# A change to a kernel

A Trainium2 kernel in Tile. Each change is traced through the code before it is run; then its result is given, and at the end why.

## The inputs

From the reference program:

~~~python
D_MODEL = 1024
BATCH = 1
SEQ = 512
DEPTH = 2
DEC_BATCH = 8
DEC_SEQ = 16
PAST_LEN = 512
CHUNK = 64
QBLOCK = 128
N_BRANCH = 4
BRANCH_W = D_MODEL // N_BRANCH
CONV_W = BRANCH_W
CONV_K = 3
DIFF_HEADS = 4
DIFF_DH = BRANCH_W // (2 * DIFF_HEADS)
DIFF_VD = 2 * DIFF_DH
DIFF_QK = DIFF_HEADS * 2 * DIFF_DH
DIFF_V = DIFF_HEADS * DIFF_VD
FOX_HEADS = 4
FOX_DH = BRANCH_W // FOX_HEADS
FOX_QKV = FOX_HEADS * FOX_DH
POOL_WINDOWS = (2, 4, 8, 16)
POOL_GROUPS = 4
POOL_W = BRANCH_W
POOL_GC = POOL_W // POOL_GROUPS
POOL_HIST = 15
D_FF = ((8 * D_MODEL + 3 * 256 - 1) // (3 * 256)) * 256
IN_SPLITS = (CONV_W, CONV_W, CONV_W, DIFF_QK, DIFF_QK, DIFF_V, FOX_QKV, FOX_QKV, FOX_QKV, FOX_HEADS, POOL_W)
N_IN = 3 * CONV_W + 2 * DIFF_QK + DIFF_V + 3 * FOX_QKV + FOX_HEADS + POOL_W
NEG_INF = -1e30
kernel_name = 'hybrid_streaming_encoder_step'
_drawn_inputs = setup_inputs
def setup_inputs(seed: int = 0) -> dict:
    key = jax.random.key(seed)
    ks = jax.random.split(key, 24)
    nrm = jax.random.normal
    f32 = jnp.float32
    return {
        'x_prompt': nrm(ks[0], (BATCH, SEQ, D_MODEL), f32),
        'x_sample': nrm(ks[1], (DEC_BATCH, DEC_SEQ, D_MODEL), f32),
        'cache_diff_k': nrm(ks[2], (DEPTH, DEC_BATCH, PAST_LEN, DIFF_HEADS, 2, DIFF_DH), f32),
        'cache_diff_v': nrm(ks[3], (DEPTH, DEC_BATCH, PAST_LEN, DIFF_HEADS, DIFF_VD), f32),
        'cache_fox_k': nrm(ks[4], (DEPTH, DEC_BATCH, PAST_LEN, FOX_HEADS, FOX_DH), f32),
        'cache_fox_v': nrm(ks[5], (DEPTH, DEC_BATCH, PAST_LEN, FOX_HEADS, FOX_DH), f32),
        'cache_fox_lf': jax.nn.log_sigmoid(3.0 + nrm(ks[6], (DEPTH, DEC_BATCH, PAST_LEN, FOX_HEADS), f32)),
        'state_conv': nrm(ks[7], (DEPTH, DEC_BATCH, CONV_K - 1, CONV_W), f32),
        'state_pool': nrm(ks[8], (DEPTH, DEC_BATCH, POOL_HIST, POOL_W), f32),
        'g_norm': 1.0 + 0.05 * nrm(ks[9], (DEPTH, 4, D_MODEL), f32),
        'w_in': nrm(ks[10], (DEPTH, D_MODEL, N_IN), f32) * D_MODEL ** -0.5,
        'b_forget': jnp.linspace(1.0, 4.0, FOX_HEADS, dtype=f32)[None] + 0.1 * nrm(ks[11], (DEPTH, FOX_HEADS), f32),
        'conv_w': nrm(ks[12], (DEPTH, CONV_K, CONV_W), f32) * CONV_K ** -0.5,
        'lambda_qk': 0.1 * nrm(ks[13], (DEPTH, 4, DIFF_DH), f32),
        'diff_subln': 1.0 + 0.05 * nrm(ks[14], (DEPTH, DIFF_VD), f32),
        'pool_w': nrm(ks[15], (DEPTH, POOL_GROUPS, POOL_GC, POOL_GC), f32) * POOL_GC ** -0.5,
        'pool_scale': 1.0 + 0.05 * nrm(ks[16], (DEPTH, POOL_W), f32),
        'w_branch': nrm(ks[17], (DEPTH, N_BRANCH, BRANCH_W, D_MODEL), f32) * BRANCH_W ** -0.5,
        'w_gate': nrm(ks[18], (DEPTH, N_BRANCH, D_MODEL, D_MODEL), f32) * D_MODEL ** -0.5,
        'b_gate': 0.01 * nrm(ks[19], (DEPTH, N_BRANCH, D_MODEL), f32),
        'w_out': nrm(ks[20], (DEPTH, D_MODEL, D_MODEL), f32) * D_MODEL ** -0.5,
        'w_ffn_in': nrm(ks[21], (DEPTH, D_MODEL, 2 * D_FF), f32) * D_MODEL ** -0.5,
        'w_ffn_out': nrm(ks[22], (DEPTH, D_FF, D_MODEL), f32) * D_FF ** -0.5,
    }
def setup_inputs(seed=0):
    import zlib
    import numpy as np
    out = dict(_drawn_inputs(seed))
    spreads = {}
    factors = {'lambda_qk': 2.732, 'b_gate': 8.0}
    for name, (base, spread) in spreads.items():
        noise = np.random.default_rng([zlib.crc32(name.encode()), seed]).standard_normal(out[name].shape)
        drawn = base * np.exp(spread * noise) if base else spread * noise
        out[name] = __import__('jax').numpy.asarray(drawn.astype(out[name].dtype))
    for name, factor in factors.items():
        out[name] = (out[name] * factor).astype(out[name].dtype)
    return out
~~~

## The kernel

This version passes the check below. Parts that the changes do not touch are left out, as marked.

~~~python
import math
from collections import deque
from contextlib import ExitStack
import concourse.bass as bass
import concourse.tile as tile
from concourse import mybir
from concourse._compat import with_exitstack
F32 = mybir.dt.float32
F32R = mybir.dt.float32r
AF = mybir.ActivationFunctionType
ALU = mybir.AluOpType
AX = mybir.AxisListType
L = 2
D = 1024
T = 640
TP = 512
NS = 8
TD = 16
PAST = 512
KEYS = PAST + TD
DFF = 2816
NJ = DFF // 128
HT = T // 2
CUT = 384
NEG = -1e30
BIG = 3.0e38
NSLOT = 33
ORDER = [0, 1, 2, 3, "v", 4, 5, 6, 7, 9, 10, 8, 11, 12, 13, 14, 15]
PACE = [2.2] * 16 + [1.8] * 16 + [1.8] + [3.6] * 8 + [5] * 9
# ... lines 30 to 35 stand in the diff
C_D = C_ID + 128
C_DD = C_D + 512
C_CM = C_DD + KEYS
C_R = C_CM + 384
C_BD = C_R + 64
C_BF = C_BD + 16
C_QS = C_BF + 8
C_IW = C_QS + 2
C_IV = C_IW + 2
C_CV = C_IV + 32
C_SL = C_CV + 2
C_END = C_SL + 2
M_BG, M_CW, M_PS, M_SL, M_BFG, M_LQ, M_END = 0, 32, 38, 40, 104, 108, 236
@with_exitstack
def encoder_step(ctx: ExitStack, tc: tile.TileContext, I, O):
    nc = tc.nc
    V, A, G, PE, SP = nc.vector, nc.scalar, nc.gpsimd, nc.tensor, nc.sync
    cpool = ctx.enter_context(tc.tile_pool(name="const", bufs=1))
    hpool = ctx.enter_context(tc.tile_pool(name="big", bufs=1))
    spool = ctx.enter_context(tc.tile_pool(name="slots", bufs=1))
    wpool = ctx.enter_context(tc.tile_pool(name="weights", bufs=2))
# ... lines 57 to 69 left out
    def alloc(dt=F32):
        i = free_slots.pop(0)
        low[0] = min(low[0], len(free_slots))
        t = spool.tile([128, T], dt, tag=f"s{i}", name=nm("s"))
        slot_of[id(t)] = (i, t)
        return t
    def free(*ts):
        for t in ts:
            i, _ = slot_of.pop(id(t))
            free_slots.append(i)
    def stat(n, tag):
        return tpool.tile([128, n], F32, tag=tag, name=nm(tag))
    def psD():
        return psd.tile([128, 2, 512], F32, tag="D", name=nm("D"))
    def psS():
        return pss.tile([128, 512], F32, tag="S", name=nm("S"))
    def psT():
        return pst.tile([128, 512], F32, tag="T", name=nm("T"))
    def psO():
        return pso.tile([128, 512], F32, tag="O", name=nm("O"))
    def f32(ap):
        return ap.bitcast(F32)
    def copy(out, in_, scale=1.0):
        A.activation(out=out, in_=in_, func=AF.Copy, scale=scale)
    def sub(out, a, b):
        V.tensor_tensor(out=out, in0=a, in1=b, op=ALU.subtract)
    def split(hi, lo, src, scale=None):
        if scale is None:
            copy(hi, src)
            sub(lo, src, f32(hi))
        else:
            copy(hi, src, scale)
            V.scalar_tensor_tensor(out=lo, in0=src, scalar=scale, in1=f32(hi), op0=ALU.mult, op1=ALU.subtract)
    late = deque()
    credit = [0.0]
    def defer(fn, cost):
        late.append((fn, cost))
    def drain(budget):
        credit[0] = min(credit[0] + budget, budget)
        while late and credit[0] > 0.0:
            fn, cost = late.popleft()
            credit[0] -= cost
            fn()
    def defer_split(hi, lo, src, done=None):
        def low():
            sub(lo, src, f32(hi))
            if done:
                done()
        defer(lambda: copy(hi, src), 0.4)
# ... lines 119 to 121 left out
    def after(delay, fn):
        uid[0] += 1
        timers.append((now[0] + delay, uid[0], fn))
        timers.sort(key=lambda x: x[:2])
# ... lines 126 to 129 left out
    def step_late():
        if late:
            late.popleft()[0]()
        elif timers:
# ... lines 134 to 138 left out
    def need(cond):
        while not cond():
            assert step_late()
    cst = I["consts"]
    def const(name, off, n, rows=128):
        t = cpool.tile([128, n], F32, tag=name, name=name)
        SP.dma_start(out=t[:rows], in_=cst[:rows, off:off + n])
        return t
    def late_consts():
        s = alloc()
        SP.dma_start(out=s[:, :384], in_=cst[:, C_CM:C_CM + 384])
        def fin():
            copy(cm, s[:, :384])
            copy(identr, ident)
            free(s)
        after(4.0, fin)
    xs = [dpool.tile([5, 128, D], F32, tag=f"xs{i}", name=f"xs{i}") for i in range(3)]
    xsrc = [I["x"], xs[0], xs[1], xs[2]]
    fsc = dpool.tile([4, T], F32, tag="fsc", name="fsc")
    chunks = []
    for l in range(L):
        for c in ORDER:
            if c == "v":
                chunks += [((k, l, i), I["w_v"][l, g, i], 1032, "n") for g, k in enumerate(("vd", "vf")) for i in range(2)]
# ... lines 163 to 168 stand in the diff
                        chunks.append((("g", l, ph, b, f), I["w_gate"][l, min(ph, 1), b, f], 1024, "n"))
                    if b == bs[0] and f > 0:
                        n = 256 * len(bs)
                        chunks.append((("b", l, ph, f - 1), I["w_branch"][l, min(ph, 1), f - 1, :, 256 * bs[0]:256 * bs[0] + n], n, "n"))
        for h, c in ((0, 0), (0, 1), (1, 0), (0, 2), (1, 1), (1, 2), (0, 3), (1, 3)):
            chunks.append((("o", l, h, c), I["w_out"][l, h, c], 1024, "nx"[h]))
        for j in range(NJ):
            if j < J0 or j % 2 == 0:
# ... lines 177 to 183 stand in the diff
            chunks.append((("fo", l, 1, c), I["w_fo"][l, 1, c], 1024, "x" if c >= 7 else "n"))
# ... lines 185 to 195 stand in the diff
    lpos = {i: n for n, i in enumerate(loads)}
    raw_t, hl_t = {}, {}
    ptr = {"dma": 0, "split": 0}
    ext = {}
    def w_dma(upto):
        while ptr["dma"] <= min(upto, len(loads) - 1):
            i = loads[ptr["dma"]]
            _, src, n, _ = chunks[i]
            t = wpool.tile([128, 1032], F32, tag="raw", name=nm("raw"))
            SP.dma_start(out=t[:, :n], in_=src)
            raw_t[i] = t
            ptr["dma"] += 1
    def w_done(i):
        raw_t.pop(i)
        w_dma(lpos[i] + 2)
    low_part = []
    def flush(E=V):
        while low_part:
            lo, raw, hi, done = low_part.pop(0)
            E.tensor_tensor(out=lo, in0=raw, in1=hi, op=ALU.subtract)
            if done:
                done()
    def w_split(upto):
        while ptr["split"] <= min(upto, len(subs) - 1):
# ... lines 220 to 227 stand in the diff
                w_dma(lpos[i])
                src = raw_t[i][:, off:off + n]
                done = (lambda i=i: w_done(i)) if end else None
            if kind == "x":
                ext[key[0]](key, raw_t[i])
                flush()
                w_done(i)
            else:
                hi = wpool.tile([128, 516], F32R, tag="whi", bufs=4, name=nm("whi"))
                lo = wpool.tile([128, 516], F32R, tag="wlo", bufs=4, name=nm("wlo"))
                copy(hi[:, :n], src)
                low_part.append((lo[:, :n], src, f32(hi[:, :n]), done))
                hl_t[j] = (hi, lo)
            ptr["split"] += 1
    def w_ahead(key, p, n=2):
        j = sidx[key, p]
        while n > 0 and j + 1 < len(subs):
            j += 1
            if subs[j][5] != "x":
                n -= 1
        w_split(j)
    def w_sub(key, p=0, ahead=2):
        j = sidx[key, p]
        w_split(j)
        flush()
        w = hl_t.pop(j)
        if ahead:
            w_ahead(key, p, ahead)
        return w
    gbc = I["g_norm"]
    def load_g(l, i):
        ts = []
        for h in range(2):
            t = alloc()
            SP.dma_start(out=t[:, :512], in_=gbc[l, i, h * 512:(h + 1) * 512].partition_broadcast(128))
            ts.append(t)
        return ts
    def load_x(src, t):
        ts = []
        for h in range(2):
            s = alloc()
            SP.dma_start(out=s[:, :512], in_=src[t, :, h * 512:(h + 1) * 512])
            ts.append(s)
        return ts
    def rstd_of(ssum, n, out):
        G.tensor_tensor(out=out, in0=ssum, in1=mhalf[:, :n], op=ALU.pow)
    def norm1(xh, gs):
        st = stat(2, "st")
        jk = alloc()
        for h in range(2):
            A.activation(out=jk[:, :512], in_=xh[h][:, :512], func=AF.Square, scale=1.0 / 32.0, accum_out=st[:, h:h + 1])
        free(jk)
        ms = stat(1, "ms")
        V.tensor_scalar(out=ms, in0=st[:, 0:1], scalar1=st[:, 1:2], scalar2=EPS, op0=ALU.add, op1=ALU.add)
# ... lines 282 to 284 left out
        for h in range(2):
            s = alloc()
            V.scalar_tensor_tensor(out=s[:, :512], in0=xh[h][:, :512], scalar=r, in1=gs[h][:, :512], op0=ALU.mult, op1=ALU.mult)
# ... lines 288 to 300 left out
    def dense_k(Dt, w, kk, x, k, halves, start, stop, cut=HT):
        whv, wlv = (t[:, kk * 128:(kk + 1) * 128] for t in w)
        xh, xl = x
        for pi, (a, b) in enumerate(((whv, xh), (whv, xl), (wlv, xh))):
            for h in halves:
                c0, c1 = (0, cut) if h == 0 else (cut, T)
                PE.matmul(Dt[:, h, :c1 - c0], a, b[:, k, c0:c1], start=(start and pi == 0), stop=(stop and pi == 2))
# ... lines 308 to 312 left out
    def dense_steps(Dt, key, x):
        for k in range(8):
            if k % 4 == 0:
                w = w_sub(key, k // 4)
            dense_k(Dt, w, k % 4, x, k, (0, 1), k == 0, k == 7)
            if k < 7:
                yield 0.5
    def ab_start(keys, x, hooks, evac_fn):
        w = []
        Ds = [psD(), psD()]
        for i in range(2):
            w.append([w_sub(keys[i], p, 0) for p in range(2)])
            if i == 0:
                w_split(sidx[keys[1], 1])
# ... lines 327 to 334 left out
    def v2(t):
        return t.rearrange("p (a b) -> p a b", a=2)
# ... lines 337 to 339 left out
    x_first = [load_x(I["x"], t) for t in range(2)]
# ... lines 341 to 343 left out
    G.memset(mhalf, -0.5)
    one1 = cpool.tile([128, 1], F32, tag="one1", name="one1")
    G.memset(one1, 1.0)
    x_first.append(load_x(I["x"], 2))
    def vtile(i):
        return hpool.tile([128, 512], F32, tag=f"V{i}", name=nm("V"))
    w_dma(0)
    x_first.append(load_x(I["x"], 3))
    w_dma(1)
    x_first.append(load_x(I["x"], 4))
    tabD = const("tabD", C_D, 512)
    tabDD = const("tabDD", C_DD, KEYS)
    identr = cpool.tile([128, 128], F32R, tag="identr", name="identr")
    cm = cpool.tile([128, 384], F32R, tag="cm", name="cm")
    summ = const("summ", C_R, 64)
    sm = const("small", C_BD, C_END - C_BD)
    def smv(off, n):
# ... lines 361 to 366 stand in the diff
            return stat(c, "m"), stat(c, "nm"), stat(c, "z"), stat(c, "rz")
        def blocks(ps, p, nb):
            for j in range(nb):
                PE.transpose(ps[:, j * 128:(j + 1) * 128], p[:, j * 128:(j + 1) * 128], ident)
        def finish_tok(o, kidx, t):
            ps = psT()
            for c in range(2):
                PE.transpose(ps[:, c * 128:(c + 1) * 128], o[:, c * 128:(c + 1) * 128], ident)
            pv = ps[:, :256].rearrange("p (c n) -> p c n", c=2)
            split(S.Ohi[:, kidx:kidx + 2, t * 128:(t + 1) * 128], S.Olo[:, kidx:kidx + 2, t * 128:(t + 1) * 128], pv)
        def diff_norm(o, n, t0, rows=128):
            g = n // 64
            box = {}
            ov = o[:rows, :n].rearrange("p (h e) -> p h e", h=g)
            def one():
                sq = alloc()
                V.tensor_tensor(out=sq[:rows, :n], in0=o[:rows, :n], in1=o[:rows, :n], op=ALU.mult)
                s4 = stat(g, "s4")
                V.tensor_reduce(out=s4[:rows], in_=sq[:rows, :n].rearrange("p (h e) -> p h e", h=g), axis=AX.X, op=ALU.add)
                free(sq)
                m4 = stat(g, "m4")
                V.tensor_scalar(out=m4[:rows], in0=s4[:rows], scalar1=1.0 / 64.0, scalar2=EPS, op0=ALU.mult, op1=ALU.add)
                r4 = stat(g, "r4")
                G.tensor_tensor(out=r4[:rows], in0=m4[:rows], in1=mhalf[:rows, :g], op=ALU.pow)
# ... lines 391 to 394 left out
            after(t0, one)
            after(t0 + 1.5, two)
        def ready(kidx):
            S.ready[kidx] = S.ready.get(kidx, 0) + 1
        def finish_prompt(kidx, norm):
# ... lines 400 to 412 left out
            for t in range(4):
                after(t0 + 0.75 * t, lambda t=t: turned(t))
        class Unit:
            def load(u):
                pass
            def prep(u):
                pass
            def fin(u):
                pass
            def soft(u):
                pass
# ... lines 424 to 427 left out
        class DiffPrompt(Unit):
            def __init__(u, i, h):
                u.i, u.h = i, h
            def scores(u):
# ... lines 432 to 443 left out
                for c in range(2):
                    V.tensor_tensor_reduce(out=u.p[c][:, :nk], in0=pss_[c][:, :nk], in1=tabD[:, 512 - nk:512], op0=ALU.add, op1=ALU.max,
                                           scale=1.0, scalar=-BIG, accum_out=m[:, c:c + 1])
# ... lines 447 to 489 left out
        class FoxPrompt(Unit):
# ... lines 491 to 497 left out
            def scores(u):
# ... lines 499 to 501 left out
                m, nmx, _, _ = softmax_stats(1)
# ... lines 503 to 505 left out
                lo = n - 256
# ... lines 507 to 510 left out
                V.tensor_tensor_reduce(out=u.p[:, :nk], in0=ps[:, :nk], in1=S.nfk[h][:, :nk], op0=ALU.add, op1=ALU.max,
                                       scale=1.0, scalar=-BIG, accum_out=m)
# ... lines 513 to 560 left out
        def prep_k(kraw, ksmp, b):
            out = []
            for f in range(2):
                raw, hi, lo = kraw[f], alloc(F32R), alloc(F32R)
# ... lines 565 to 571 left out
        def split_v(vs):
            out = []
            for t in vs:
                hi, lo = alloc(F32R), alloc(F32R)
# ... lines 576 to 654 left out
        class DiffDecode(Decode):
# ... lines 656 to 668 left out
            def scores(u):
                pss_ = [psS(), psS()]
                for f in range(2):
                    hi, lo = u.kk[f]
# ... lines 673 to 750 left out
        def put(n, piece, fn, first=False):
# ... lines 752 to 783 left out
    def layer(l, Htag, Otag, hT, first_units):
        S = Layer()
        S.late = None
        S.pd = {}
        last = l == L - 1
        sml = cpool.tile([128, M_END], F32, tag="sml", name=nm("sml"))
        SP.dma_start(out=sml, in_=I["small"][l])
        hist = alloc()
        SP.dma_start(out=hist[:, :272], in_=I["hist"][l])
        lam_init = 0.8 - 0.6 * math.exp(-0.3 * l)
        S.Ohi, S.Olo = big(Otag + "h"), big(Otag + "l")
        hi, lo = hT
        Vt = [vtile(t) for t in range(5)]
        S.V = Vt
        lfx = cpool.tile([128, 5, 4], F32, tag="lfx", name=nm("lfx"))
        hb = cpool.tile([128, 32], F32, tag="hb", name=nm("hb"))
        S.hb = hb
        S.sml = sml
# ... lines 802 to 830 left out
        def ev_ac(Dt, f):
# ... lines 832 to 840 left out
            part = {}
# ... lines 842 to 846 left out
            def add(i):
                o = 2 - i
                w = part[i]
                G.tensor_tensor(out=y[:, o:640], in0=y[:, o:640], in1=w[:, o:640], op=ALU.add)
                free(w)
# ... lines 852 to 868 left out
        def ev_pu(Dt, f):
# ... lines 870 to 885 left out
            def double():
                cur, w = st["cur"], st["w"]
                dst = st["spare"] or pair()
# ... lines 889 to 913 left out
            def parts(i):
# ... lines 915 to 933 left out
        def pool_mm(f):
            dh, dl = S.pd.pop(f)
            wh, wl = S.pw[:, f * 128:(f + 1) * 128], S.pw[:, 256 + f * 128:256 + (f + 1) * 128]
            for h in range(2):
# ... lines 938 to 940 left out
                split(S.Ohi[:, 6 + f, h * HT:(h + 1) * HT], S.Olo[:, 6 + f, h * HT:(h + 1) * HT], ps[:, :HT],
                      scale=sml[:, M_PS + f:M_PS + f + 1])
# ... lines 943 to 953 left out
        def ev_qk(Dt, f, kind):
            raw = alloc()
            scale = 1.0
            if kind[1] == "q":
                scale = smv(C_QS + f, 1) if kind == "dq" else 0.125
# ... lines 959 to 962 left out
            dst = S.__dict__.setdefault(kind, {})
# ... lines 964 to 973 left out
            def stack(key, rows, n, last):
                t = alloc(F32R)
                for i, (which, r) in enumerate(rows):
                    src = f32(hl[which][r:r + n, :512])
# ... lines 978 to 1000 left out
        def evac_in(c, Dt):
            if c in evac:
                fn, f = evac[c]
                fn(Dt, f)
            else:
                kind = {1: "dq", 2: "dk", 6: "fq", 7: "fk"}[c // 2]
                ev_qk(Dt, c % 2, kind)
        def v_unit(key, grp):
            o, tt, d0, d1 = psO(), psT(), psD(), psD()
            acc = [o[:, :258], tt[:, :258], d0[:, 0, :258], d1[:, 0, :258], d1[:, 1, :258]]
            for c in range(4):
                wh, wl = (w.rearrange("p (k n) -> p k n", k=2) for w in w_sub((key, l, c // 2), c % 2))
                for kk in range(2):
                    k = 2 * c + kk
                    for t in range(5):
                        xh, xl = hi[:, k, t * 128:(t + 1) * 128], lo[:, k, t * 128:(t + 1) * 128]
# ... lines 1017 to 1020 left out
            for t in range(5):
# ... lines 1022 to 1024 left out
                dst = O["dv" if grp == 0 else "fv"][l, t * 128:(t + 1) * 128]
                after(1.0 + t, lambda t=t, dst=dst: SP.dma_start(out=dst, in_=Vt[t][:, 256 * grp:256 * grp + 256]))
            yield
        def forget():
# ... lines 1029 to 1031 left out
            a, e, s, s2, p = (w[:, i * n:(i + 1) * n] for i in range(5))
# ... lines 1033 to 1059 left out
        def foxd_setup():
# ... lines 1061 to 1073 left out
            def parts():
# ... lines 1075 to 1092 left out
        S.foxd_setup = foxd_setup
        S.fsc = fsc
        S.nfk = {}
        def unit_in(c):
            Dt = psD()
            yield from dense_steps(Dt, ("in", l, c), hT)
            evac_in(c, Dt)
            yield
        def p0():
# ... lines 1102 to 1104 left out
            for c in ORDER[2:7]:
                if c == "v":
                    yield from v_unit("vd", 0)
                    yield from v_unit("vf", 1)
                    forget()
                else:
                    yield from unit_in(c)
        def p1a():
            for c in ORDER[7:]:
                yield from unit_in(c)
                if c == ORDER[7]:
                    S.vslot, S.vslot2 = alloc(F32R), alloc(F32R)
                    split(S.vslot[:, :512], S.vslot2[:, :512], Vt[4])
# ... lines 1118 to 1120 left out
        S.merged = []
        S.ready = {}
        S.att = None
        def demand(kidx):
            while S.ready.get(kidx, 0) < 2:
                if S.ready.get(kidx, 0) < 2 and not step_late():
                    next(S.att)
        def gates(ph):
            bs = PHASES[ph]
            brs = [(0, 3, 1, 2)[2 * min(ph, 1) + b] for b in bs]
            def branch(f, tg):
                wb = [w[:, :256 * len(bs)].rearrange("p (b k c) -> p b k c", k=2, c=128) for w in w_sub(("b", l, ph, f))]
                for b, br in enumerate(brs):
                    if br in (1, 2):
                        demand(2 * br)
                    Dt = psD()
                    c = 0
                    for k in range(2):
                        for w, x in ((wb[0], S.Ohi), (wb[0], S.Olo), (wb[1], S.Ohi)):
                            for h in range(2):
                                PE.matmul(Dt[:, h, :HT], w[:, b, k, :], x[:, 2 * br + k, h * HT:(h + 1) * HT], start=(c == 0), stop=(c == 5))
                            c += 1
                    flush()
                    V.scalar_tensor_tensor(out=v2(tg[b]), in0=v2(tg[b]), scalar=1.0, in1=Dt[:, :, :HT], op0=ALU.add, op1=ALU.mult)
                def gather():
                    acc = mp.get(f)
                    for t in tg:
                        if acc is None:
                            acc = mp[f] = t
                        else:
                            V.tensor_tensor(out=acc, in0=acc, in1=t, op=ALU.add)
                            free(t)
                def emit():
                    mh, ml = alloc(F32R), alloc(F32R)
                    split(mh, ml, mp[f], scale=0.5)
                    free(mp.pop(f))
                    S.merged.append((mh, ml))
# ... lines 1158 to 1163 stand in the diff
                for b, br in zip(bs, brs):
                    Dt = psD()
                    yield from dense_steps(Dt, ("g", l, ph, b, f), hT)
                    t = alloc()
                    A.activation(out=v2(t), in_=Dt[:, :, :HT], func=AF.Tanh, scale=0.5, bias=hb[:, 8 * br + f:8 * br + f + 1])
                    tg.append(t)
                    yield
# ... lines 1171 to 1180 stand in the diff
                w = w or 0.5
                flush()
                tick(w)
                drain((1.3 if S.att is None else 0.8) * w)
                cr += w
                while S.att is not None and cr > 0.0:
                    c = next(S.att, None)
                    if c is None:
                        S.att = None
                    else:
                        cr -= c
        first_units(evac_in)
        drive(p0())
        S.att = attention(l, S)
# ... lines 1195 to 1201 stand in the diff
            def accs(h):
                a, b = psD(), psD()
                return [psO(), psT(), b[:, 0, :], a[:, 0, :], (a, b)[h][:, 1, :]]
            def mm(ps, t, k, w, first, last):
                ah, al = lhs(k, t)
                wh, wl = w
                for pi, (a, b) in enumerate(((ah, wh), (ah, wl), (al, wh))):
                    PE.matmul(ps, a, b, start=(first and pi == 0), stop=(last and pi == 2))
            gs = load_g(l, gi)
            acc = accs(0)
            for n, k in enumerate(order):
                ahead(n)
                w = w_sub((key, l, 0, k // 2), k % 2)
# ... lines 1215 to 1219 left out
            for t in range(5):
                V.tensor_tensor(out=mix[t], in0=acc[t], in1=gs[0][:, :512], op=ALU.mult)
                A.activation(out=jk[:, :512], in_=acc[t], func=AF.Square, scale=1.0 / 32.0, accum_out=st0[:, t:t + 1])
            free(jk, gs[0])
            acc = accs(1)
            for c in h1_chunks:
                for kk in range(2):
                    w = w_sub((key, l, 1, c), kk)
                    for t in range(5):
                        mm(acc[t], t, 2 * c + kk, [v[:, :512] for v in w], c == 0 and kk == 0, False)
                    rel(key, 2 * c + kk)
            nx = nxt["first"]
            if nx:
                w_split(sidx[nx[0], 1])
# ... lines 1234 to 1238 left out
            def scaled(t):
                s1 = stat(1, "s1")
                jk, y = alloc(), alloc()
                A.activation(out=jk[:, :512], in_=acc[t], func=AF.Square, scale=1.0 / 32.0, accum_out=s1)
                V.tensor_tensor(out=y[:, :512], in0=acc[t], in1=gs[1][:, :512], op=ALU.mult)
                free(jk)
                ms = stat(1, "ms")
                V.tensor_scalar(out=ms, in0=s1, scalar1=st0[:, t:t + 1], scalar2=EPS, op0=ALU.add, op1=ALU.add)
# ... lines 1247 to 1249 left out
            def update(t):
                x = xt[t]
                y, r = ys.pop(t)
                for h, m in enumerate((mix[t], y[:, :512])):
# ... lines 1254 to 1280 left out
            free(gs[1])
# ... lines 1282 to 1284 left out
            def start(evac_fn):
# ... lines 1286 to 1288 left out
                ab_start(nx, (nxt["hi"], nxt["lo"]), ({2: mid}, {6: lambda: turned(4)}), evac_fn)
# ... lines 1290 to 1292 left out
        def rel(key, k):
            for t in rel_map.pop((key, k), ()):
# ... lines 1295 to 1299 left out
        S.win = {}
        def ext_o(key, raw):
            c = key[3]
            split(whh[:, 2 * c:2 * c + 2, 0:512], whl[:, 2 * c:2 * c + 2, 0:512], raw[:, :1024].rearrange("p (k n) -> p k n", k=2))
            for k in (2 * c, 2 * c + 1):
                S.win[k] = (whh[:, k, 0:512], whl[:, k, 0:512])
        ext["o"] = ext_o
        h2 = (big(Otag + "h"), big(Otag + "l"))
        def lhs_o(k, t):
            return tuple(m[:, t * 128:(t + 1) * 128] for m in S.merged[k])
        start = mix_phase(8, lhs_o, "o", range(8), (), range(8), 1, xsrc[2 * l], xsrc[2 * l + 1],
                          {"first": (("fi", l, 0, 0), ("fi", l, 0, 1)), "g": (l, 2), "hi": h2[0], "lo": h2[1]}, lambda n: need(lambda: len(S.merged) > n))
# ... lines 1312 to 1314 left out
        def ev_fi(j, g, Dt):
            if j == 0:
                views = lambda s: [(s[:, :CUT], Dt[:, 0, :CUT]), (s[:, CUT:], Dt[:, 1, :T - CUT])]
            else:
                views = lambda s: [(v2(s), Dt[:, :, :HT])]
            if g == 0:
                acts[j] = alloc()
                for a, ps in views(acts[j]):
                    A.activation(out=a, in_=ps, func=AF.Silu)
            else:
                for a, ps in views(acts[j]):
                    V.tensor_tensor(out=a, in0=ps, in1=a, op=ALU.mult)
        blk = {}
        def load_blocks(j):
            if j < NJ and j % 2:
                blk[j] = [vtile(q) for q in range(4)]
                for q in range(4):
                    SP.dma_start(out=blk[j][q], in_=I["w_fi"][l, j, q // 2, :, 512 * (q % 2):512 * (q % 2) + 512])
        def blocks_of(j):
            if j % 2 == 0 and j not in blk:
# ... lines 1335 to 1407 stand in the diff
                for w in dense_steps(Dt, ("fi", l, j, g), h2):
# ... lines 1409 to 1423 stand in the diff
            xh, xl = moving[p]
            for k in range(4):
                a, b = wh[:, k * 128:(k + 1) * 128], wl[:, k * 128:(k + 1) * 128]
                for pi, (w, x) in enumerate(((a, xh), (a, xl), (b, xh))):
                    PE.matmul(ps[:, :HT], w, x[k], start=(k == 0 and pi == 0), stop=(k == 3 and pi == 2))
                if k == 1:
                    flush()
                    tick(1.0)
            return ps[:, :HT]
        def strassen(j):
            act, X, Y = alloc(), alloc(), alloc()
            acts[j] = act
            s1, u2, u3, c22 = X[:, :HT], X[:, HT:], Y[:, :HT], Y[:, HT:]
            def add(out, a, b, op=ALU.add):
                V.tensor_tensor(out=out, in0=a, in1=b, op=op)
            p1 = product(psO(), j, 0)
            for fn in tail[:1]:
                fn()
            copy(s1, p1)
            p6 = product(psS(), j, 1)
            for fn in tail[1:]:
                fn()
            tail.clear()
# ... lines 1447 to 1453 stand in the diff
            p2 = product(psD()[:, 0, :], j, 4)
            add(s1, p2, s1)
            A.activation(out=act[:, :HT], in_=s1, func=AF.Silu)
            p4 = product(psD()[:, 0, :], j, 5)
            add(s1, u3, p4, ALU.subtract)
            add(act[:, :HT], act[:, :HT], s1, ALU.mult)
            p3 = product(psS(), j, 6)
            add(u2, p3, u2)
            def gate():
                A.activation(out=act[:, HT:], in_=u2, func=AF.Silu)
            def last():
                V.tensor_tensor(out=act[:, HT:], in0=act[:, HT:], in1=c22, op=ALU.mult)
                free(X, Y)
            tail.extend((gate, last))
        for j in range(J0, NJ):
            strassen(j)
        pair = {}
        def convert(n):
            if n >= NJ:
# ... lines 1473 to 1482 left out
            split(*pair[k], acts[k])
# ... lines 1484 to 1486 left out
        for fn in tail:
            fn()
        S.win = {}
        def ext_fo(key, raw):
            c = key[3]
            for kk in range(2):
                k = 2 * c + kk
                wh, wl = alloc(F32R), alloc(F32R)
                split(wh[:, :512], wl[:, :512], raw[:, kk * 512:(kk + 1) * 512])
                S.win[k] = (wh[:, :512], wl[:, :512])
                rel_map[("w", k)] = (wh, wl)
        ext["fo"] = ext_fo
        def lhs_f(k, t):
            return tuple(m[:, t * 128:(t + 1) * 128] for m in pair[k])
        if last:
            nxt = {"first": None, "g": None}
        else:
            nh = (big(Otag + "h"), big(Otag + "l"))
            nxt = {"first": (("in", l + 1, 0), ("in", l + 1, 1)), "g": (l + 1, 0), "hi": nh[0], "lo": nh[1]}
# ... lines 1506 to 1508 left out
    with tc.manual_schedule():
        h0 = (big("Ph"), big("Pl"))
        def first(evac_fn):
# ... lines 1512 to 1531 left out
def _constants():
# ... lines 1533 to 1539 left out
    row = np.arange(128)
# ... lines 1541 to 1561 left out
    selb = np.zeros((80, 8, 128), np.float32)
    bias = np.zeros((16, KEYS), np.float32)
# ... lines 1564 to 1570 left out
def _pack(a):
    import numpy as np
    A = np.ascontiguousarray
# ... lines 1574 to 1598 left out
    fi = a["w_ffn_in"].reshape(L, 8, 128, 2, NJ, 128)
# ... lines 1600 to 1666 left out
~~~

## The check

Each version is built for the chip and then run in the instruction-level simulator with its race detector on. The run must end, and the outputs must be finite and agree with the reference within bounds. A version can fail by a data race, a semaphore race, a deadlock, NaN or inf, wrong values, a read of memory that it has not written, or a refusal by the build. The simulator fills memory that was never written with NaN and refuses most reads of bytes that still belong to an earlier tile. Tile gives a tile its slot at its first write; tiles of one tag take their slots in the order in which the code first writes them, while other ready work may be reordered; a deadlock over slots is found when the kernel is built.

## Change 1, to the kernel above

~~~diff
--- before.py
+++ after.py
@@ -30,6 +30,7 @@
 START = 5.0
 PHASES = ((0, 1), (0,), (1,))
 J0 = 3
+GATE_F = 5
 FO_ORDER = (4, 0, 1, 2, 3, 5, 6, 7, 8, 9, 10)
 EPS = 1e-6
 C_ID = 0
@@ -163,6 +164,14 @@
             else:
                 chunks.append((("in", l, c), I["w_in"][l, c], 1024, "n"))
         for ph, bs in enumerate(PHASES):
+            if ph == 2:
+                for p in range(5):
+                    for part, f in (((0,), 2 * p - 2), ((1, 2), 2 * p - 1), ((3, 4, 5, 6), -1)):
+                        if p < 4:
+                            chunks.append((("gs", l, p), None, part, "s"))
+                        if f >= 0:
+                            chunks.append((("b", l, 2, f), I["w_branch"][l, 1, f, :, 256:512], 256, "n"))
+                continue
             for f in range(9):
                 for b in bs if f < 8 else bs[:1]:
                     if f < 8:
@@ -177,7 +186,7 @@
                 for g in range(2):
                     chunks.append((("fi", l, j, g), I["w_fi"][l, j, g], 1024, "n" if j < J0 else "r"))
             if j >= J0:
-                chunks.append((("fs", l, j), None, 0, "s"))
+                chunks.append((("fs", l, j), None, range(7), "s"))
         for c in FO_ORDER:
             chunks.append((("fo", l, 0, c), I["w_fo"][l, 0, c], 1024, "n"))
         for c in (0, 1, 2, 3, 7, 4, 8, 5, 9, 6, 10):
@@ -185,11 +194,15 @@
     index = {c[0]: i for i, c in enumerate(chunks)}
     subs, sidx, loads = [], {}, []
     for i, (key, _, n, kind) in enumerate(chunks):
-        parts = 7 if kind == "s" else 2 if kind == "n" and n > 512 else 1
-        if kind != "s":
-            loads.append(i)
+        if kind == "s":
+            for p in n:
+                sidx[key, p] = len(subs)
+                subs.append((key, p, i, 0, 512, kind, False))
+            continue
+        loads.append(i)
         if kind == "r":
             continue
+        parts = 2 if kind == "n" and n > 512 else 1
         for p in range(parts):
             sidx[key, p] = len(subs)
             subs.append((key, p, i, p * (n // parts), n // parts, kind, p == parts - 1))
@@ -220,8 +233,7 @@
             j = ptr["split"]
             key, p, i, off, n, kind, end = subs[j]
             if kind == "s":
-                src, done = ext["fs"](key, p)
-                n = 512
+                src, done = ext[key[0]](key, p)
             else:
                 if i not in raw_t and lpos[i] >= ptr["dma"]:
                     flush()
@@ -361,6 +373,61 @@
         return sm[:, off - C_BD:off - C_BD + n]
     class Layer:
         pass
+    wsum = {}
+    def weight_sums(key, blocks):
+        a11, a12, a21, a22 = blocks
+        s1, s2, s3, s4 = (alloc() for _ in range(4))
+        for o, x, y, op in ((s1, a21, a22, ALU.add), (s2, s1[:, :512], a11, ALU.subtract), (s3, a11, a21, ALU.subtract),
+                            (s4, a12, s2[:, :512], ALU.subtract)):
+            G.tensor_tensor(out=o[:, :512], in0=x, in1=y, op=op)
+        wsum[key] = (s1, s2, s3, s4)
+    def product_weights(key, p, blocks, freed):
+        if p in (0, 4, 5):
+            return blocks()[{0: 0, 4: 1, 5: 3}[p]], freed if p == 5 else None
+        src = wsum[key][{1: 1, 2: 2, 3: 0, 6: 3}[p]]
+        return src[:, :512], lambda: free(src)
+    def quadrant(h, r, c):
+        return [[x[:, 4 * r + k, c * HT:(c + 1) * HT] for k in range(4)] for x in h]
+    def token_sums(h, dst, at, step=0.6):
+        hv = [f32(x) for x in h]
+        def quad(x, r, c, q):
+            return hv[x][:, 4 * r + 2 * q:4 * r + 2 * q + 2, c * HT:(c + 1) * HT]
+        def chain(E, out, first, terms, q):
+            o = v2(out)
+            for n, (x, r, c, op) in enumerate(terms):
+                a = o if n else quad(0, *first, q) if isinstance(first, tuple) else v2(first)
+                E.tensor_tensor(out=o, in0=a, in1=quad(x, r, c, q), op=op)
+        t = {}
+        P_, M_ = ALU.add, ALU.subtract
+        def form(q):
+            t[q] = [alloc() for _ in range(4)]
+            chain(V, t[q][0], (0, 1), ((0, 0, 0, M_), (1, 0, 1, P_), (1, 0, 0, M_)), q)
+            chain(G, t[q][2], (1, 1), ((0, 0, 1, M_), (1, 1, 1, P_), (1, 0, 1, M_)), q)
+        def form2(q):
+            o = v2(t[q][1])
+            V.tensor_tensor(out=o, in0=quad(0, 1, 1, q), in1=v2(t[q][0]), op=M_)
+            V.tensor_tensor(out=o, in0=o, in1=quad(1, 1, 1, q), op=P_)
+        def form4(q):
+            chain(V, t[q][3], t[q][1], ((0, 1, 0, M_), (1, 1, 0, M_)), q)
+            t["formed"] = q
+        def hi(i, q):
+            copy(dst(i, q)[0], t[q][i])
+        def lo(i, q):
+            d = dst(i, q)
+            sub(d[1], t[q][i], f32(d[0]))
+            free(t[q][i])
+            t["done"] = t.get("done", 0) + 1
+        for q in range(2):
+            for fn in (form, form2, form4):
+                after(at, lambda fn=fn, q=q: fn(q))
+                at += 2.5 * step
+        for q in range(2):
+            for i in (0, 1, 3, 2):
+                if dst(i, q):
+                    after(at, lambda i=i, q=q: hi(i, q))
+                    after(at + step, lambda i=i, q=q: lo(i, q))
+                    at += step
+        return t
     def attention(l, S):
         slopes = [2.0 ** (-8.0 * (h + 1.0) / 4) for h in range(4)]
         def softmax_stats(c):
@@ -1158,6 +1225,9 @@
                 defer(gather, 0.75)
                 if ph == len(PHASES) - 1:
                     defer(emit, 0.75)
+            if ph == 2:
+                yield from strassen_gates(brs[0], branch)
+                return
             pend = None
             for f in range(8):
                 tg = []
@@ -1171,10 +1241,123 @@
                     if b == bs[0] and f > 0:
                         branch(f - 1, pend)
                         yield
+                if ph == 1:
+                    prepare_gates(f)
                 pend = tg
             branch(7, pend)
-            if ph < len(PHASES) - 1:
+            yield
+        gq = {}
+        def load_gates(p):
+            if p < 4:
+                t = [alloc() if p % 2 else vtile(q) for q in range(4)]
+                gq["blk", p] = t
+                for q in range(4):
+                    SP.dma_start(out=t[q][:, :512], in_=I["w_gate"][l, 1, 1, 2 * p + q // 2, :, 512 * (q % 2):512 * (q % 2) + 512])
+        def gate_sums(p):
+            if p < 4:
+                weight_sums(("gs", l, p), [t[:, :512] for t in gq["blk", p]])
+        def ext_gs(key, p):
+            n = key[2]
+            t = gq["blk", n]
+            def done():
+                if n % 2:
+                    free(*t)
+                load_gates(n + 2)
+            return product_weights(key, p, lambda: [x[:, :512] for x in t], done)
+        ext["gs"] = ext_gs
+        def prepare_gates(f):
+            if f == 2:
+                load_gates(0)
+            elif f == GATE_F:
+                gq["t2"] = [(alloc(F32R), alloc(F32R)) for q in range(2)]
+                row = {0: 0, 1: 6}
+                gq["t"] = token_sums(hT, lambda i, q: None if i == 3 else gq["t2"][q] if i == 2 else [x[:, row[i] + q, :] for x in (S.Ohi, S.Olo)], 1.0)
+            elif f == 7:
+                gate_sums(0)
+                need(lambda: gq["t"].get("formed") == 1)
+                for k in range(4):
+                    src = v2(gq["t"][k // 2][3])[:, k % 2]
+                    split(hi[:, k, HT:], lo[:, k, HT:], src)
+                free(*[gq["t"][q][3] for q in range(2)])
+        def strassen_gates(br, branch):
+            def t_op(i):
+                if i == 3:
+                    return quadrant(hT, 0, 1)
+                if i == 2:
+                    return [[gq["t2"][k // 2][x][:, (k % 2) * HT:(k % 2 + 1) * HT] for k in range(4)] for x in range(2)]
+                r = 0 if i == 0 else 6
+                return [[x[:, r + k // 2, (k % 2) * HT:(k % 2 + 1) * HT] for k in range(4)] for x in (S.Ohi, S.Olo)]
+            moving = [quadrant(hT, 0, 0), t_op(1), t_op(2), t_op(0), quadrant(hT, 1, 0), t_op(3), quadrant(hT, 1, 1)]
+            out = {}
+            def product(ps, n, p):
+                wh, wl = w_sub(("gs", l, n), p)
+                xh, xl = moving[p]
+                for k in range(4):
+                    a, b = wh[:, k * 128:(k + 1) * 128], wl[:, k * 128:(k + 1) * 128]
+                    for pi, (w, x) in enumerate(((a, xh), (a, xl), (b, xh))):
+                        PE.matmul(ps[:, :HT], w, x[k], start=(k == 0 and pi == 0), stop=(k == 3 and pi == 2))
+                    if k == 1:
+                        yield
+                out["p"] = ps[:, :HT]
+            def add(o, a, b, op=ALU.add):
+                V.tensor_tensor(out=o, in0=a, in1=b, op=op)
+            def tanh(t, half, src, f):
+                A.activation(out=t[:, half * HT:(half + 1) * HT], in_=src, func=AF.Tanh, scale=0.5, bias=hb[:, 8 * br + f:8 * br + f + 1])
+            for _ in S.att or ():
+                pass
+            S.att = None
+            free(S.nfd, *S.selb, S.vslot, S.vslot2)
+            load_gates(1)
+            need(lambda: gq["t"].get("done") == 6)
+            tail = []
+            pend = []
+            for n in range(4):
+                f = 2 * n
+                ta, tb, X, Y = alloc(), alloc(), alloc(), alloc()
+                s1, u2, u3, c22 = X[:, :HT], X[:, HT:], Y[:, :HT], Y[:, HT:]
+                yield from product(psO(), n, 0)
+                copy(s1, out["p"])
+                for fn in tail:
+                    fn()
                 yield
+                if pend:
+                    branch(f - 2, [pend[0]])
+                    yield
+                yield from product(psS(), n, 1)
+                add(u2, out["p"], s1)
+                yield
+                yield from product(psS(), n, 2)
+                add(u3, out["p"], u2)
+                yield
+                if pend:
+                    branch(f - 1, [pend[1]])
+                    yield
+                yield from product(psT(), n, 3)
+                add(c22, out["p"], u3)
+                add(u2, out["p"], u2)
+                tanh(tb, 1, c22, f + 1)
+                gate_sums(n + 1)
+                yield
+                yield from product(psD()[:, 0, :], n, 4)
+                add(s1, out["p"], s1)
+                tanh(ta, 0, s1, f)
+                yield
+                yield from product(psD()[:, 0, :], n, 5)
+                add(s1, u3, out["p"], ALU.subtract)
+                tanh(tb, 0, s1, f + 1)
+                yield
+                yield from product(psS(), n, 6)
+                add(u2, out["p"], u2)
+                def end(ta=ta, u2=u2, f=f, X=X, Y=Y):
+                    tanh(ta, 1, u2, f)
+                    free(X, Y)
+                tail = [end]
+                pend = [ta, tb]
+                yield
+            tail[0]()
+            branch(6, pend[:1])
+            branch(7, pend[1:])
+            free(*[t for p in gq["t2"] for t in p])
         def drive(gen):
             cr = 0.0
             for w in gen:
@@ -1195,7 +1378,6 @@
         drive(p1a())
         for ph in range(len(PHASES)):
             drive(gates(ph))
-        free(S.nfd, *S.selb, S.vslot, S.vslot2)
         def mix_phase(nk, lhs, key, order, h1_chunks, win, gi, xin, xout, nxt, ahead):
             mix = [vtile(t) for t in range(5)]
             st0 = tpool.tile([128, 5], F32, tag="st0", bufs=2, name=nm("st0"))
@@ -1335,73 +1517,24 @@
                 t = [raw_t[index["fi", l, j, g]] for g in range(2)]
                 blk[j] = [t[q // 2][:, 512 * (q % 2):512 * (q % 2) + 512] for q in range(4)]
             return blk[j]
-        wsum = {}
-        def weight_sums(j):
-            if j >= NJ:
-                return
-            a11, a12, a21, a22 = blocks_of(j)
-            s1, s2, s3, s4 = (alloc() for _ in range(4))
-            for o, x, y, op in ((s1, a21, a22, ALU.add), (s2, s1[:, :512], a11, ALU.subtract), (s3, a11, a21, ALU.subtract),
-                                (s4, a12, s2[:, :512], ALU.subtract)):
-                G.tensor_tensor(out=o[:, :512], in0=x, in1=y, op=op)
-            wsum[j] = (s1, s2, s3, s4)
+        def sums(j):
+            if j < NJ:
+                weight_sums(("fs", l, j), blocks_of(j))
         def ext_fs(key, p):
             j = key[2]
-            s1, s2, s3, s4 = wsum[j]
-            src = blocks_of(j)[{0: 0, 4: 1, 5: 3}[p]] if p in (0, 4, 5) else (s2, s3, s1, s4)[{1: 0, 2: 1, 3: 2, 6: 3}[p]]
-            done = None
-            if p in (1, 2, 3, 6):
-                done = lambda: free(src)
-            elif p == 5:
-                def done():
-                    del blk[j]
-                    if j % 2:
-                        load_blocks(j + 2)
-                    else:
-                        for g in range(2):
-                            w_done(index["fi", l, j, g])
-            return src[:, :512], done
+            def done():
+                del blk[j]
+                if j % 2:
+                    load_blocks(j + 2)
+                else:
+                    for g in range(2):
+                        w_done(index["fi", l, j, g])
+            return product_weights(key, p, lambda: blocks_of(j), done)
         ext["fs"] = ext_fs
         tq = (big(Htag + "h"), big(Htag + "l"))
-        hv = [f32(x) for x in h2]
-        def token_sums():
-            def quad(x, r, c, q):
-                return hv[x][:, 4 * r + 2 * q:4 * r + 2 * q + 2, c * HT:(c + 1) * HT]
-            def chain(E, dst, first, terms, q):
-                o = v2(dst)
-                for n, (x, r, c, op) in enumerate(terms):
-                    E.tensor_tensor(out=o, in0=quad(0, *first, q) if n == 0 and isinstance(first, tuple) else (v2(first) if n == 0 else o),
-                                    in1=quad(x, r, c, q), op=op)
-            t = {}
-            P_, M_ = ALU.add, ALU.subtract
-            def form(q):
-                t[q] = [alloc() for _ in range(4)]
-                chain(V, t[q][0], (0, 1), ((0, 0, 0, M_), (1, 0, 1, P_), (1, 0, 0, M_)), q)
-                chain(G, t[q][2], (1, 1), ((0, 0, 1, M_), (1, 1, 1, P_), (1, 0, 1, M_)), q)
-            def form2(q):
-                o = v2(t[q][1])
-                V.tensor_tensor(out=o, in0=quad(0, 1, 1, q), in1=v2(t[q][0]), op=M_)
-                V.tensor_tensor(out=o, in0=o, in1=quad(1, 1, 1, q), op=P_)
-            def form4(q):
-                chain(V, t[q][3], t[q][1], ((0, 1, 0, M_), (1, 1, 0, M_)), q)
-            def hi(i, q):
-                copy(tq[0][:, 2 * i + q, :], t[q][i])
-            def lo(i, q):
-                sub(tq[1][:, 2 * i + q, :], t[q][i], f32(tq[0][:, 2 * i + q, :]))
-                free(t[q][i])
-            at = 0.0
-            for q in range(2):
-                for fn in (form, form2, form4):
-                    after(at, lambda fn=fn, q=q: fn(q))
-                    at += 1.5
-            for q in range(2):
-                for i in (0, 1, 3, 2):
-                    after(at, lambda i=i, q=q: hi(i, q))
-                    after(at + 0.6, lambda i=i, q=q: lo(i, q))
-                    at += 0.6
         load_blocks(J0)
         start(lambda i, Dt: ev_fi(0, i, Dt))
-        token_sums()
+        token_sums(h2, lambda i, q: [x[:, 2 * i + q, :] for x in tq], 0.0)
         for j in range(1, J0):
             for g in range(2):
                 Dt = psD()
@@ -1409,15 +1542,13 @@
                     flush()
                     tick(w)
                 if j == J0 - 1 and g == 0:
-                    weight_sums(J0)
+                    sums(J0)
                 ev_fi(j, g, Dt)
                 tick(0.5)
         need(lambda: not timers)
-        def h2_op(r, c):
-            return [[x[:, 4 * r + k, c * HT:(c + 1) * HT] for k in range(4)] for x in h2]
         def t_op(i):
             return [[x[:, 2 * i + k // 2, (k % 2) * HT:(k % 2 + 1) * HT] for k in range(4)] for x in tq]
-        moving = [h2_op(0, 0), t_op(1), t_op(2), t_op(0), h2_op(1, 0), t_op(3), h2_op(1, 1)]
+        moving = [quadrant(h2, 0, 0), t_op(1), t_op(2), t_op(0), quadrant(h2, 1, 0), t_op(3), quadrant(h2, 1, 1)]
         tail = []
         def product(ps, j, p):
             wh, wl = w_sub(("fs", l, j), p)
@@ -1447,7 +1578,7 @@
             add(u2, p6, s1)
             p7 = product(psS(), j, 2)
             add(u3, p7, u2)
-            weight_sums(j + 1)
+            sums(j + 1)
             p5 = product(psT(), j, 3)
             add(c22, p5, u3)
             add(u2, p5, u2)
~~~

### Trace

1. The diff, hunk by hunk.
- `GATE_F = 5` is a new constant.
- Chunks: phase 2 loses its gate loads. It lists `("gs", l, p)` in parts (0), (1,2), (3..6), with `("b", l, 2, f)` between them.
- `("fs", l, j)` now carries `range(7)`. The `subs` builder iterates it, and `ext[key[0]]` dispatches.
- `weight_sums`, `product_weights`, `quadrant` and `token_sums` are hoisted. They use slot tags `s*`.
- `gates` branches into `strassen_gates`. `prepare_gates` touches tags V0..V3, slots, rows 0,1,6,7 of `S.Ohi/S.Olo`, and `hT` rows 0..3 in columns 320..640.
- The attention slots are freed earlier.
- The FFN part is rewired to the shared helpers.

2. Does the FFN rewrite keep its values? Before, `(s2, s3, s1, s4)` was indexed 0,1,2,3 for p=1,2,3,6. Now `(s1,s2,s3,s4)` is indexed by `{1: 1, 2: 2, 3: 0, 6: 3}`, giving s2, s3, s1, s4. Blocks 0, 1, 3 still serve p=0, 4, 5, and `done` still goes with p=5. The sub entry carries n=512. The `token_sums` destinations `2 * i + q` are unchanged. The start is 0.0 and the step 2.5*0.6 = 1.5 as before. Same values.

3. Does the weight order match consumption? List for p=0: gs0 parts 0..6. For p=1: gs1.0, b0, gs1.1, gs1.2, b1, gs1.3..6. For p=4: b6, b7. In the code, n=0 has an empty `pend`, so products 0..6 run. n=1 runs product 0, `branch(0)`, products 1 and 2, `branch(1)`, products 3..6. The end runs `branch(6)` and `branch(7)`. These agree. The slice `[l, 1, f, :, 256:512]` equals the old one for `bs[0]` = 1.

4. Does the lookahead of two call `ext_gs` before its source exists? At f=7 of phase 1, `branch(6)` takes b6 and splits ahead b7 and gs0.0. That needs only `gq["blk", 0]`, loaded at f=2. Then `prepare_gates(7)` runs `gate_sums(0)`, and `branch(7)` splits gs0.1, whose sum exists by then. The lookahead of gs0.5 reaches gs0.6 and gs1.0, and `load_gates(1)` ran before the loop. gs1.1 is first reached from `w_sub` of gs1.0, after `gate_sums(1)`, which follows product 3 of n=0. Each source precedes its reader.

5. Block reuse: `done` of gs0.5 calls `load_gates(2)`, writing V0..V3 again. Block 0's readers are the sums at f=7 and parts 0, 4, 5. `done` runs in `flush` after the low subtraction is traced, so no later reader holds the old tiles. `done` of gs1.5 frees four slots and `load_gates(3)` takes four. `gate_sums(2)` and `gate_sums(3)` come one trip later. `load_gates(4)` does nothing.

6. Are V0..V3 still the attention's values when `load_gates(0)` runs at f=2 of phase 1? `branch(0, ...)` at f=1 calls `demand(2)`, which advances `S.att` until `ready[2]` reaches 2, the diff branch in full. The unit order in `attention` is left out. The pace list, 16, 16, then the rest, fits prompt units first and decode afterwards. If so, all prompt readers of `Vt[0..3]` were traced by then. Decode uses `Vt[4]` through `S.vslot`, and load 0 writes only V0..V3. No printed line contradicts this, but the proof lies in left-out lines.

7. Are rows 0,1,6,7 free? Phase 0 has `brs` = 0 and 3, whose rows are 0,1 and 6,7, and its `branch(7)` is traced before phase 1. Phase 1 reads rows 2,3 and phase 2 rows 4,5. The sums start at f=5 of phase 1. Writing T1 to rows 0,1 and T2 to rows 6,7 therefore destroys nothing needed. `t_op` reads r=0 and r=6 with `k // 2` and half `k % 2`, the layout of `v2(t)`.

8. Does overwriting `hi[:, k, HT:]` for k=0..3 damage anything? It follows the f=7 dense steps, the last full use of `hT`. `need(... "formed" == 1)` makes sure that q=1's `form4` has run, so every read of quadrant (0,1) is already traced. The remaining `hi`/`lo` timers read only `t` and the high parts `d[0]`, not `hT`. The moving list uses quadrants (0,0), (1,0), (1,1) and `t_op(3)` = (0,1), now T4. Tile orders these overlaps as tracked accesses.

9. Does `need(... "done" == 6)` terminate? i=3 gives a `dst` of None and is skipped, leaving three i times two q = 6 low steps. The slots `t[q][3]` are freed at f=7, the others in `lo`. `t2` holds four slots and is freed at the end. No double free.

10. Output mapping: product 4 gives the even f's first half, product 5 the odd f's first half, product 6 the even f's second half, and `c22` the odd f's second half. That is the FFN's mapping of block pairs q//2 = 0, 1. The bias column is `8 * br + f`. `end` writes `ta`'s second half before `branch(f - 2, [pend[0]])`. `tail` is reassigned each trip, so `X, Y` are freed once.

11. PSUM: product destinations use tags O, S, S, T, D, D, S, each at 320 fp32 = 1280 bytes, inside one 2 KiB bank as the Trainium skill's PSUM page demands. Each product is evacuated before its tag must come round again, including across a `branch`, which takes a D tile. GpSimd's new work touches SBUF tiles only.

12. Attention is exhausted without ticks, then `S.nfd`, `S.selb` and the v slots are freed. Could a pending timer still read them? Decode scores and value products belong to generator pieces, while delayed finishes normalise and transpose results. Those lines are left out. `demand(4)` at `branch(0)` of n=1 can still fire pending timers through `step_late`.

13. Slots: at n=3 roughly 14 for merged and sums, 4 tanh, 2 to 4 X/Y, 4 block, up to 4 sums and 4 `t2`, near 32 of 33 at the worst overlap, though the weight sums are mostly released by then. The totals at f=5..7 of phase 1 depend on unseen attention holdings, so no exact sum can be formed.

14. Weighing: the algebra, order, lookahead and overwrites all close. The riskiest new access is the overwrite of `hi[:, k, HT:]`, closed by the `need(... "formed" == 1)` line and its place after the last dense step. What stays open is slot pressure and the V tiles against attention order, both in left-out lines. The forecast is a pass.

Verdict before the run: it passes the check (chance of passing: 73 in 100).

### Result

The version passed the check.

## Why change 1 passed

A near version read memory that it had not written, or went out of bounds:

~~~text
RuntimeError: Attempt to read data for sbuf tensor s1306_5906 (id: 986) accessed memory that's potentially conflicting with
  - s1266_5715 (line 74, id: 952)
~~~

From that version to this one:

~~~diff
--- before.py
+++ after.py
@@ -410,4 +410,5 @@
         def form4(q):
             chain(V, t[q][3], t[q][1], ((0, 1, 0, M_), (1, 1, 0, M_)), q)
+            t["formed"] = q
         def hi(i, q):
             copy(dst(i, q)[0], t[q][i])
@@ -416,4 +417,5 @@
             sub(d[1], t[q][i], f32(d[0]))
             free(t[q][i])
+            t["done"] = t.get("done", 0) + 1
         for q in range(2):
             for fn in (form, form2, form4):
@@ -1273,4 +1275,5 @@
             elif f == 7:
                 gate_sums(0)
+                need(lambda: gq["t"].get("formed") == 1)
                 for k in range(4):
                     src = v2(gq["t"][k // 2][3])[:, k % 2]
@@ -1306,4 +1309,5 @@
             free(S.nfd, *S.selb, S.vslot, S.vslot2)
             load_gates(1)
+            need(lambda: gq["t"].get("done") == 6)
             tail = []
             pend = []
~~~

The easiest place to break is the hand-over from timed work to the first products. `token_sums` queues its parts with `after`, starting at 1.0 once `f == GATE_F`. The formulas fall at 1.0 to 8.5 and the copies and low-part subtractions into `gq["t2"]`, row pairs 0,1 and 6,7 run from 10.0 to 13.6. By the printed yields, f=6 and f=7 advance about 4.5 each, so about 9 has passed when `prepare_gates(7)` runs. Draining `S.att` adds no tick. The copies are then still queued when product 0 begins.

`need(lambda: gq["t"].get("done") == 6)` runs the timers until all six `lo` calls are traced, so every T operand has its writer in program order before product 1, 2 or 3 reads it. `need(... "formed" == 1)` guards `t[q][3]` and the reads of the quadrant then overwritten; by these figures the formulas have already run when it is reached.

The near version lacks both waits. Its message reports a read of slot tile `s1306` on bytes conflicting with `s1266`. Likely this is a low-part `t2` tile read by product 2 before its timed `lo` step (first due at 11.8, when about 11.5 has passed), in a slot that held an older tile; the message does not name the operand. The rule is in the check, and the message fits it: most reads need an earlier write of that tile, and most reads of bytes that still belong to an earlier tile are refused. Tile's dependencies follow the traced order and cannot supply a write that comes later.

The trace in hindsight. The forecast was right. Step 9 decided it: the wait for the six counted `lo` calls places the writers before the readers. Step 9 tested only that the wait ends and never set the timer times against the yields, so it did not show that the wait is required.

Steps 6, 12 and 13 rested on left-out lines: attention order, pending timers, slot holdings. The pass shows, for the build and the simulator, no slot deadlock and no read that the simulator refuses. Chip behaviour was not run.

To carry over. When operands are produced by timer callbacks and a generator then consumes them, add up the timer delays against the ticks available before the first read, and find the wait that forces every producer to be traced first.
